# A change to a kernel

A Trainium2 kernel in Tile. Each change is traced through the code before it is run; then its result is given, and at the end why.

## The inputs

From the reference program:

~~~python
D_MODEL = 1024
BATCH = 1
SEQ = 1024
DEPTH = 1
EPS = 1e-6
N_BRANCH = 3
BRANCH_WIDTH = D_MODEL // 2
GLA_HEADS = 4
GLA_DV = BRANCH_WIDTH // GLA_HEADS
GLA_DK = GLA_DV // 2
GLA_RANK = 16
GLA_TAU = 16.0
GLA_CHUNK = 16
GLA_QK = GLA_HEADS * GLA_DK
GLA_V = GLA_HEADS * GLA_DV
SC_WIDTH = BRANCH_WIDTH
CONV_K = 3
DIL_PATTERNS = ((128, 1), (512, 4), (2048, 16))
DIL_GROUPS = len(DIL_PATTERNS)
DIL_HEADS = 4
DIL_HD = BRANCH_WIDTH // DIL_HEADS
DIL_W = DIL_GROUPS * DIL_HEADS * DIL_HD
DIL_BLOCK = 128
ROPE_THETA = 10000.0
D_FF = 2816
IN_SIZES = (GLA_QK, GLA_QK, GLA_V, GLA_V, GLA_RANK,
            SC_WIDTH, SC_WIDTH, SC_WIDTH,
            DIL_W, DIL_W, DIL_W)
IN_COLS = sum(IN_SIZES)
kernel_name = "hybrid_gated_gla_shortconv_dilated_attn"
_drawn_inputs = setup_inputs
def setup_inputs(seed: int = 0) -> dict:
    key = jax.random.key(seed)
    ks = jax.random.split(key, 24)
    f32 = jnp.float32
    def nrm(k, shape, scale):
        return jax.random.normal(k, shape, f32) * scale
    def gain(k, shape):
        return 1.0 + 0.02 * jax.random.normal(k, shape, f32)
    x = jax.random.normal(ks[0], (BATCH, SEQ, D_MODEL), f32)
    offset = jax.random.randint(ks[1], (BATCH, 1), 0, 4096, dtype=jnp.int32)
    positions = (offset + jnp.arange(SEQ, dtype=jnp.int32)[None, :]).astype(jnp.int32)
    return {
        "x": x,
        "positions": positions,
        "w_in": nrm(ks[2], (DEPTH, D_MODEL, IN_COLS), D_MODEL ** -0.5),
        "w_alpha_up": nrm(ks[3], (DEPTH, GLA_RANK, GLA_QK), GLA_RANK ** -0.5),
        "b_alpha": nrm(ks[4], (DEPTH, GLA_QK), 0.1),
        "gla_norm_g": gain(ks[5], (DEPTH, GLA_DV)),
        "sc_conv_w": nrm(ks[6], (DEPTH, CONV_K, SC_WIDTH), CONV_K ** -0.5),
        "w_gate": nrm(ks[7], (DEPTH, D_MODEL, N_BRANCH * D_MODEL), D_MODEL ** -0.5),
        "b_gate": nrm(ks[8], (DEPTH, N_BRANCH * D_MODEL), 0.02),
        "w_branch": nrm(ks[9], (DEPTH, N_BRANCH, BRANCH_WIDTH, D_MODEL), BRANCH_WIDTH ** -0.5),
        "w_mix_out": nrm(ks[10], (DEPTH, D_MODEL, D_MODEL), D_MODEL ** -0.5),
        "pre_mix_g": gain(ks[11], (DEPTH, D_MODEL)),
        "post_mix_g": gain(ks[12], (DEPTH, D_MODEL)),
        "pre_ffn_g": gain(ks[13], (DEPTH, D_MODEL)),
        "post_ffn_g": gain(ks[14], (DEPTH, D_MODEL)),
        "w_ff_gate": nrm(ks[15], (DEPTH, D_MODEL, D_FF), D_MODEL ** -0.5),
        "w_ff_up": nrm(ks[16], (DEPTH, D_MODEL, D_FF), D_MODEL ** -0.5),
        "ff_conv_w": nrm(ks[17], (DEPTH, CONV_K, D_FF), CONV_K ** -0.5),
        "ff_conv_b": nrm(ks[18], (DEPTH, D_FF), 0.02),
        "w_ff_down": nrm(ks[19], (DEPTH, D_FF, D_MODEL), D_FF ** -0.5),
    }
def setup_inputs(seed=0):
    import zlib
    import numpy as np
    out = dict(_drawn_inputs(seed))
    spreads = {}
    factors = {'b_alpha': 3.052,
     'gla_norm_g': 5.73,
     'b_gate': 8.0,
     'post_mix_g': 3.507,
     'pre_ffn_g': 3.299,
     'post_ffn_g': 4.964,
     'ff_conv_b': 4.892}
    for name, (base, spread) in spreads.items():
        noise = np.random.default_rng([zlib.crc32(name.encode()), seed]).standard_normal(out[name].shape)
        drawn = base * np.exp(spread * noise) if base else spread * noise
        out[name] = __import__('jax').numpy.asarray(drawn.astype(out[name].dtype))
    for name, factor in factors.items():
        out[name] = (out[name] * factor).astype(out[name].dtype)
    return out
~~~

## The kernel

This version passes the check below. Parts that the changes do not touch are left out, as marked.

~~~python
import math
from contextlib import ExitStack, nullcontext
import numpy as np
import concourse.bass as bass
from concourse import mybir
from concourse._compat import with_exitstack
F32 = mybir.dt.float32
F32R = mybir.dt.float32r
I32 = mybir.dt.int32
U8 = mybir.dt.uint8
AF = mybir.ActivationFunctionType
OP = mybir.AluOpType
T = 1024
D = 1024
FF = 2816
EPS = 1e-6
HD = 128
SCALE = HD ** -0.5
THETA = 10000.0
IN_COLS = 7696
COL_GQ, COL_GK, COL_GV, COL_GO, COL_A = 0, 256, 512, 1024, 1536
COL_SB, COL_SC, COL_SX = 1552, 2064, 2576
COL_DQ, COL_DK, COL_DV = 3088, 4624, 6160
NEG = -1.0e30
K_ID, K_MA, K_M2, K_INV = 0, 128, 384, 512
K_ALL = 513
M_ID, M_LV = 0, 128
M_ALL = 128 + 7 * 64
C_BG, C_SW, C_FW, C_FB, C_BA = 0, 24, 36, 102, 124
C_ALL = 126
# ... lines 31 to 48 left out
def two_pi_parts():
    parts, rest = [], 2.0 * math.pi
    for _ in range(5):
        e = math.floor(math.log2(rest))
        q = 2.0 ** (e - 5)
        v = math.floor(rest / q) * q
        parts.append(v)
        rest -= v
    parts.append(rest)
    return parts
@with_exitstack
def trunk(ctx: ExitStack, tc, x, positions, w_in, w_alpha_up, b_alpha, gla_norm_g, sc_conv_w,
# ... lines 61 to 63 left out
    V, S, G, PE = nc.vector, nc.scalar, nc.gpsimd, nc.tensor
    main = ctx.enter_context(tc.tile_pool(name="main", bufs=1))
    rawp = ctx.enter_context(tc.tile_pool(name="raw", bufs=3))
    wp = ctx.enter_context(tc.tile_pool(name="wp", bufs=2))
    sm = ctx.enter_context(tc.tile_pool(name="sm", bufs=2))
    psum = ctx.enter_context(tc.tile_pool(name="psum", bufs=1, space=bass.MemoryType.PSUM))
    dram = ctx.enter_context(tc.tile_pool(name="dram", bufs=1, space=bass.MemoryType.DRAM))
    def pt(tag, name):
        return psum.tile([128, 512], F32, name=name, tag=tag,
                         bufs={"g": 4, "s": 2, "t": 1, "o": 1}[tag])
    def slot(tag, shape, dt=F32, name=None):
        return main.tile(shape, dt, name=name or tag, tag=tag)
    d_sig = dram.tile([3 * D, T], F32, name="d_sig")
    d_ysc = dram.tile([512, T], F32, name="d_ysc")
    d_qk = dram.tile([2, 1536, T], F32, name="d_qk")
    d_gqk = dram.tile([512, T], F32, name="d_gqk")
    d_go = dram.tile([8, 128, 512], F32, name="d_go")
    d_v = dram.tile([3, T, 512], F32, name="d_v")
    d_x1 = dram.tile([T, D], F32, name="d_x1")
    d_act = dram.tile([FF, T], F32, name="d_act")
    d_st = [dram.tile([48, 128], F32, name=f"d_st{i}") for i in range(4)]
    d_c = [dram.tile([3, T], F32, name=f"d_c{i}") for i in range(4)]
    cst = main.tile([128, K_ALL], F32, name="cst")
# ... lines 87 to 90 left out
    mk = main.tile([128, M_ALL], U8, name="mk")
    identm = mk[:, :128]
    def row_bcast(dst, src, n, off=0):
        nc.sync.dma_start(dst, bass.AP(tensor=src.tensor, offset=src.offset + off, ap=[[0, 128], [1, n]]))
# ... lines 95 to 98 left out
    w_br2 = w_branch.rearrange("l b r c -> (l b r) c")
    w_mix2 = w_mix_out.rearrange("l r c -> (l r) c")
# ... lines 101 to 103 left out
    eps = main.tile([128, 1], F32, name="eps")
    V.memset(eps, EPS)
    S.activation(sm.tile([128, 1], F32, name="rq"), eps, AF.Sqrt)
    def rstd(ss, n, w=1):
        if w == 2:
            s1 = sm.tile([128, 1], F32, name="rs")
            V.tensor_tensor(s1, ss[:, :1], ss[:, 1:], op=OP.add)
            ss, w = s1, 1
        q = sm.tile([128, w], F32, name="rq")
        S.activation(q, ss, AF.Sqrt, bias=eps, scale=1.0 / n)
        v = sm.tile([128, w], F32, name="rv")
        V.tensor_scalar(v, ss, 1.0 / n, EPS, op0=OP.mult, op1=OP.add)
        r0 = sm.tile([128, w], F32, name="rr")
        V.reciprocal(r0, q)
        t = sm.tile([128, w], F32, name="rt")
# ... lines 119 to 124 left out
        r = sm.tile([128, w], F32, name="ro")
        V.tensor_tensor(r, r0, t, op=OP.mult)
        return r
    def split(h, l, src, eng=V):
        S.activation(h, src, AF.Copy)
        eng.tensor_tensor(l, src, h.bitcast(F32), op=OP.subtract)
    class W:
        pass
    def wload(aps, shape):
        raws = []
        for ap in aps:
            raws.append(rawp.tile([128, shape[0] // len(aps), shape[1]], F32, name="raw", tag="raw"))
            nc.sync.dma_start(raws[-1], ap)
        return raws
    def wunit(aps, shape, pool=None, raws=None, eng=V):
        u = W()
        a, n = shape
        if pool is None:
            u.h = wp.tile([128, a, n], F32R, name="wh", tag="wh")
            u.l = wp.tile([128, a, n], F32R, name="wl", tag="wl")
        else:
            u.h, u.l = pool
        step = a // len(aps)
        for i, ap in enumerate(aps):
            raw = raws[i] if raws else wload([ap], [step, n])[0]
            split(u.h[:, i * step:(i + 1) * step], u.l[:, i * step:(i + 1) * step], raw, eng)
        return u
    def cols_of(src, c0, n=256, k=8):
        v = src.rearrange("(k p) c -> p k c", p=128)
        h = k // 2
        return [v[:, :h, c0:c0 + n], v[:, h:k, c0:c0 + n]], [k, n]
    def wcols(src, c0, n=256, k=8):
        return wunit(*cols_of(src, c0, n, k))
    def gemm_row(ps, u, c0, kw, kx, xs, st, en):
        a, b = u.h[:, kw, c0:c0 + 128], u.l[:, kw, c0:c0 + 128]
        for h in range(2):
            PE.matmul(ps[h], a, xs[h][0][:, kx, :], start=st, stop=False)
        for h in range(2):
            PE.matmul(ps[h], a, xs[h][1][:, kx, :], start=False, stop=False)
        for h in range(2):
            PE.matmul(ps[h], b, xs[h][0][:, kx, :], start=False, stop=en)
    def gemm(wl_, c0, ks, xs, name):
        ps = [pt("g", f"{name}{h}") for h in range(2)]
        wh, wl = wl_
        nk = len(ks)
        for i, (kw, kx) in enumerate(ks):
            st, en = i == 0, i == nk - 1
            a = wh[:, kw, c0:c0 + 128]
            b = wl[:, kw, c0:c0 + 128]
            for h in range(2):
                PE.matmul(ps[h], a, xs[h][0][:, kx, :], start=st, stop=False)
            for h in range(2):
                PE.matmul(ps[h], a, xs[h][1][:, kx, :], start=False, stop=False)
            for h in range(2):
                PE.matmul(ps[h], b, xs[h][0][:, kx, :], start=False, stop=en)
        return ps
# ... lines 181 to 213 left out
    def seven(src, c0, B, Ts, tmp, dst, use):
# ... lines 215 to 219 left out
        for i in range(2):
            sets.append([wp.tile([128, 4, 4, 128], F32R, name=n, tag=n) for n in ("wh", "wl")])
# ... lines 222 to 224 left out
        G.tensor_tensor(s1, A21, A22, op=OP.add)
        split(*op(2), s1)
        G.tensor_tensor(s2, s1, A11, op=OP.subtract)
        split(*op(3), s2)
        G.tensor_tensor(s1, A12, s2, op=OP.subtract)
        split(*op(4), s1)
        G.tensor_tensor(A21, A11, A21, op=OP.subtract)
# ... lines 232 to 235 left out
        def prod(ps, a, b, first):
            for k in range(4):
                for n, (x, y) in enumerate(((0, 0), (0, 1), (1, 0))):
                    PE.matmul(ps, a[x][:, k], b[y][:, k], start=first and k == 0 and n == 0,
                              stop=k == 3 and n == 2, skip_group_check=not first)
        X, Y, Z = pt("g", "sX"), pt("s", "sY"), pt("g", "sZ")
# ... lines 242 to 246 left out
        V.tensor_tensor(c11, c11, Y, op=OP.add)
# ... lines 248 to 255 left out
        V.tensor_tensor(c12, c12, Z, op=OP.add)
        prod(X, op(5), tt(2), False)
        V.tensor_tensor(c22, c22, X, op=OP.add)
        use(0, 1, c12)
        use(1, 1, c22)
        def rest():
            prod(X, op(6), tt(3), False)
            use(1, 0, X)
        pending.append(rest)
    pending = []
    def last_product():
        while pending:
            pending.pop(0)()
    class Ring:
        def __init__(self, aps):
            self.aps, self.n = aps, 0
        def __call__(self, *_):
            self.n += 1
            return self.aps[(self.n - 1) % len(self.aps)]
    def halves_ring(tags=("t0", "t1", "t2")):
        ts = [slot(t, [128, 2, 512], name="ring") for t in tags]
        return Ring([t[:, i] for t in ts for i in range(2)])
    H = [[main.tile([128, 8, 512], F32R, name=f"H{h}{c}", tag=f"H{h}{c}") for c in "hl"] for h in range(2)]
    def to_channels(src, t, dst):
        hh, hl = dst[t // 4]
        c0 = (t % 4) * 128
        for q in range(2):
            p = pt("s", "tr")
            for k in range(4):
                PE.transpose(p[:, k * 128:(k + 1) * 128], src[:, (q * 4 + k) * 128:(q * 4 + k + 1) * 128], ident)
            pv = p.rearrange("p (k t) -> p k t", k=4)
            split(hh[:, q * 4:q * 4 + 4, c0:c0 + 128], hl[:, q * 4:q * 4 + 4, c0:c0 + 128], pv)
# ... lines 288 to 302 left out
    for t in range(8):
        xt = xg[t // 4][:, t % 4]
        ss = sm.tile([128, 1], F32, name="ss")
# ... lines 306 to 308 left out
        V.scalar_tensor_tensor(xt2, xt, r, gpre, op0=OP.mult, op1=OP.mult)
# ... lines 310 to 322 left out
    cols = main.tile([128, C_ALL], F32, name="cols")
# ... lines 324 to 326 left out
    ggl = main.tile([128, 128], F32, name="ggl")
    row_bcast(ggl, gla_norm_g, 128)
    wup = main.tile([32, 256], F32, name="wup")
# ... lines 330 to 333 left out
    TS = [slot(f"G{i}", [128, 2, 4, 512], F32R, name=f"T{i}") for i in range(4)]
    STMP = [fr[:, 3, :512], fr[:, 3, 512:]]
    def gate_out(dt):
        def use(i, l, c, to=None):
            d = dt + i
            o = to if to is not None else (ring() if (i, l) == (1, 0) else c)
            S.activation(o, c, AF.Sigmoid, bias=cols[:, C_BG + d:C_BG + d + 1])
            nc.sync.dma_start(d_sig[d * 128:(d + 1) * 128, l * 512:l * 512 + 512], o)
        return use
# ... lines 343 to 347 left out
        hs = lambda l: slice(l * 512, l * 512 + 512)
        def use_c(i, l, c):
            if (i, l) == (1, 0):
                S.activation(cx[1][:, hs(0)], c, AF.Copy)
        def use_x(i, l, c, jp=jp):
            V.tensor_tensor(cx[i][:, hs(l)], cx[i][:, hs(l)], c, op=OP.mult)
            if (i, l) in ((0, 1), (1, 0)):
                j = 2 * jp + i
                w = [cols[:, C_SW + 4 * a + j:C_SW + 4 * a + j + 1] for a in range(3)]
                S.activation(y[i], cx[i], AF.Copy, scale=w[2])
                V.scalar_tensor_tensor(y[i][:, 1:], cx[i][:, :T - 1], w[1], y[i][:, 1:], op0=OP.mult, op1=OP.add)
                V.scalar_tensor_tensor(y[i][:, 2:], cx[i][:, :T - 2], w[0], y[i][:, 2:], op0=OP.mult, op1=OP.add)
        def use_b(i, l, c, jp=jp):
            V.tensor_tensor(y[i][:, hs(l)], y[i][:, hs(l)], c, op=OP.mult)
            r = (2 * jp + i) * 128
            nc.sync.dma_start(d_ysc[r:r + 128, hs(l)], y[i][:, hs(l)])
# ... lines 364 to 368 left out
    pos = rawp.tile([128, T], I32, name="pos", tag="raw")
# ... lines 370 to 372 left out
    MAGIC = 1.5 * 2.0 ** 23
# ... lines 374 to 377 left out
    PI = 3.14159265
    V.tensor_scalar(nn, ang, PI, -2.0 * math.pi, op0=OP.is_gt, op1=OP.mult)
    V.tensor_tensor(ang, ang, nn, op=OP.add)
    V.tensor_scalar(nn, ang, -PI, 2.0 * math.pi, op0=OP.is_lt, op1=OP.mult)
    V.tensor_tensor(ang, ang, nn, op=OP.add)
# ... lines 383 to 391 left out
    DIL = (1, 4, 16)
    SW = Ring([fr[:, 2, :512], fr[:, 2, 512:]])
# ... lines 394 to 412 left out
    def gla_out(w):
        def use(i, l, c):
            o = ring() if (i, l) == (1, 0) else c
            if w == 0 or o is not c:
                S.activation(o, c, AF.Copy, scale=0.125 if w == 0 else 1.0)
            r = (2 * w + i) * 128
            nc.sync.dma_start(d_gqk[r:r + 128, l * 512:l * 512 + 512], o)
        return use
    seven(w_in2, COL_GQ, H, TS, STMP, ring, gla_out(0))
    seven(w_in2, COL_GK, H, TS, STMP, ring, gla_out(1))
    vops = Ring([wp.tile([128, 2, 4, 256], F32R, name=n, tag=n) for n in ("wh", "wl", "wh", "wl")])
    vsrc = [fr[:, i].rearrange("p (k c) -> p k c", k=4) for i in range(4)]
    vsrc = Ring(vsrc + [rawp.tile([128, 4, 256], F32, name="vsrc", tag="raw") for i in range(3)])
    vout = Ring([slot(t, [128, T], name="vout") for t in ("t0", "t1", "t2")])
    def seven_tok(g):
        v = w_in2.rearrange("(k p) c -> p k c", p=128)
        c0 = COL_DV + 512 * g
        A = {}
# ... lines 431 to 435 left out
        def op(src):
            o = vops()
            split(o[:, 0], o[:, 1], src)
            return o
        def add(o, a, b, how=OP.subtract):
            G.tensor_tensor(o, a, b, op=how)
            return o
        blk = lambda j, l: (H[l][0][:, 4 * j:4 * j + 4], H[l][1][:, 4 * j:4 * j + 4])
        tt = lambda i: (TS[i][:, 0], TS[i][:, 1])
        def prod(ps, a, b, first):
            for t in range(4):
                o = ps[t // 2][:, t % 2 * 256:t % 2 * 256 + 256]
                ts = slice(t * 128, t * 128 + 128)
                for k in range(4):
                    for n, (x, y) in enumerate(((0, 0), (1, 0), (0, 1))):
                        PE.matmul(o, b[y][:, k, ts], a[:, x, k], start=first and t % 2 == 0 and k == 0 and n == 0,
                                  stop=k == 3 and n == 2, skip_group_check=not first or t % 2 == 1)
        def copy(c, ps):
            for h in range(2):
                S.activation(c[:, h * 512:h * 512 + 512], ps[h], AF.Copy)
        def plus(c, ps):
            for h in range(2):
                V.tensor_tensor(c[:, h * 512:h * 512 + 512], c[:, h * 512:h * 512 + 512], ps[h], op=OP.add)
        def store(c, i, l):
            nc.sync.dma_start(d_v[g, l * 512:l * 512 + 512, i * 256:i * 256 + 256].rearrange("(t p) e -> p t e", p=128),
                              c.rearrange("p (t e) -> p t e", t=4))
        X = [pt("g", "vX") for h in range(2)]
# ... lines 463 to 466 left out
        Y = [pt("s", "vY") for h in range(2)]
# ... lines 468 to 470 left out
        Z = [pt("g", "vZ") for h in range(2)]
# ... lines 472 to 484 left out
        def rest():
            prod(X, o, tt(3), False)
            c21 = vout()
            copy(c21, X)
            store(c21, 1, 0)
# ... lines 490 to 494 left out
    PQ = slot("G1", [128, 4, T], name="gPQ")
    for j in range(4):
        nc.sync.dma_start(qk[:, j], d_gqk[j * 128:(j + 1) * 128])
    wa_raw = rawp.tile([128, 8, 16], F32, name="wa_raw", tag="raw")
    wa = rawp.tile([128, 8, 32], F32R, name="wa", tag="raw")
# ... lines 500 to 527 left out
    G.memset(PQ[:, 2:4], 0.0)
    gv = slot("G3", [128, 8, 512], name="gv")
    gsg = Ring([t[:, i] for t in (slot("t0", [128, 2, 512], name="sg0"), slot("t1", [128, 2, 512], name="sg1"))
                for i in range(2)])
    def tok_piece(u, name, tp):
        p = pt("g", name).rearrange("p (a c) -> p a c", a=2)
        for a in range(2):
            t = 2 * tp + a
            hh, hl = H[t // 4]
            cs = slice((t % 4) * 128, (t % 4) * 128 + 128)
            for k in range(8):
                PE.matmul(p[:, a], hh[:, k, cs], u.h[:, k], start=k == 0, stop=False)
                PE.matmul(p[:, a], hh[:, k, cs], u.l[:, k], start=False, stop=False)
                PE.matmul(p[:, a], hl[:, k, cs], u.h[:, k], start=False, stop=k == 7)
        return p
    def pieces():
# ... lines 544 to 548 left out
        for n in range(2):
            u = wcols(w_in2, COL_GO + n * 256)
            for tp in (2, 3, 0, 1):
                p = tok_piece(u, "gop", tp)
                sg = gsg()
                S.activation(sg, p.rearrange("p a c -> p (a c)"), AF.Silu)
                s4 = sg.rearrange("p (a e) -> p a e", e=128)
                G.tensor_tensor(s4, s4, ggl[:, None, :].to_broadcast([128, 4, 128]), op=OP.mult)
                nc.sync.dma_start(d_go[n * 4 + tp], sg)
                yield
    Sb = slot("G2", [128, 8, 4, 128], name="Sb")
    G.memset(Sb, 0.0)
    lv = slot("G4", [128, 4, T], name="lv")
    G.memset(lv, 0.0)
    qkf = qk.rearrange("p a t -> p (a t)")
    PQf = PQ.rearrange("p a t -> p (a t)")
    lvf = lv.rearrange("p a t -> p (a t)")
    def gla_diag():
        for bp in range(4):
            for w in range(2):
                bs = slice(w * 64, w * 64 + 64)
                p = pt("s", "gd").rearrange("p (c i) -> p c i", i=128)
                for c in range(4):
                    ts = slice((2 * bp + c // 2) * 128, (2 * bp + c // 2) * 128 + 128)
                    PE.matmul(p[:, c], qk[bs, 2 + c % 2, ts], qk[bs, c % 2, ts], start=True, stop=True)
                V.copy_predicated(Sb[:, 2 * bp:2 * bp + 2].rearrange("p b (a w) i -> p w (b a) i", w=2)[:, w],
                                  identm[:, None, :].to_broadcast([128, 4, 128]), p)
    def gla_level(l):
# ... lines 577 to 599 left out
        for bp in range(4):
            p = pt("s", "gs").rearrange("p (c i) -> p c i", i=128)
            for c in range(4):
                b, a = 2 * bp + c // 2, c % 2
                PE.matmul(p[:, c], ks[:, a, b * 128:b * 128 + 128],
                          lvf[:, (a * 8 + b) * 128:(a * 8 + b) * 128 + 128], start=True, stop=True)
            o = Sb[:, 2 * bp:2 * bp + 2].rearrange("p b h (n w s) -> p (b h) n w s", w=2, s=s)[:, :, :, 1]
            V.copy_predicated(o, m[:, None].to_broadcast([128, 8, 64 // s, s]),
# ... lines 608 to 613 left out
        for _ in range(2 if l else 3):
            next(more, None)
    for _ in more:
        pass
    def again(src, j, hi, lo, eng=V):
        raw = rawp.tile([128, T], F32, name="yr", tag="raw")
        nc.sync.dma_start(raw, src[j * 128:(j + 1) * 128])
        split(hi, lo, raw, eng)
    yh, yl, zh, zl = [main.tile([128, 4, T], F32R, name=f"y{t}", tag=t) for t in ("H0h", "H0l", "H1h", "H1l")]
    for j in range(4):
        again(d_ysc, j, zh[:, j], zl[:, j], G if j < 2 else V)
    b4 = slot("G4", [128, 4, T], name="dE")
    wps = Ring([wp.tile([128, 2, 4, 256], F32R, name=n, tag=n) for n in ("wh", "wl")])
    m01 = [wp.tile([128, 2, T], F32, name="m01", tag=n) for n in ("wh", "wl")]
    m01 = [t[:, i] for t in m01 for i in range(2)] + [b4[:, i] for i in range(4)]
    dec = sm.tile([128, 2, 8], F32, name="dec", bufs=1)
    S.activation(PQ[:, :2], PQ[:, :2], AF.Exp, scale=1.0 / 16.0)
# ... lines 631 to 642 left out
    ssg = sm.tile([128, 32], F32, name="ssg", bufs=1)
    state = None
    states = slot("t2", [128, 2, 2, 128], name="states")
    for b in range(8):
        po = [pt(tag, "go")[:, :256].rearrange("p (a e) -> p a e", a=2) for tag in "ot"]
        for h in range(4):
            bs = slice((h % 2) * 64, (h % 2) * 64 + 64)
            p = po[h % 2][:, h // 2]
            PE.matmul(p, Sb[:, b, h], gv[:, b, h * 128:h * 128 + 128], start=True, stop=b == 0)
            if b:
                PE.matmul(p, qk[bs, h // 2, b * 128:b * 128 + 128], state[bs, h // 2], start=False, stop=True)
        if b < 7:
            p2 = pt("s", "gst")[:, :256].rearrange("p (a e) -> p a e", a=2)
            for h in range(4):
                bs = slice((h % 2) * 64, (h % 2) * 64 + 64)
                PE.matmul(p2[bs, h // 2], kin[:, b, h * 64:h * 64 + 64], gv[:, b, h * 128:h * 128 + 128],
                          start=True, stop=True)
            new = states[:, b % 2]
            for a in range(2):
# ... lines 662 to 673 left out
    for n in range(2):
        for tp in range(4):
            sg = gsg()
            nc.sync.dma_start(sg, d_go[n * 4 + tp])
            y4 = gv[:, 2 * tp:2 * tp + 2, n * 256:n * 256 + 256].rearrange("p b (h e) -> p b h e", h=2)
            r4 = rg.rearrange("p (b h) -> p b h", h=4)[:, 2 * tp:2 * tp + 2, 2 * n:2 * n + 2]
            V.tensor_tensor(y4, y4, r4[:, :, :, None].to_broadcast([128, 2, 2, 128]), op=OP.mult)
            sgv = sg.rearrange("p (a c) -> p a c", a=2)
            G.tensor_tensor(sgv, sgv, gv[:, 2 * tp:2 * tp + 2, n * 256:n * 256 + 256], op=OP.mult)
            pT = pt("s", "yT")
# ... lines 684 to 687 left out
            split(yh[:, 2 * n:2 * n + 2, ts], yl[:, 2 * n:2 * n + 2, ts], pT.rearrange("p (h t) -> p h t", h=2))
    b0 = slot("G0", [128, 4, T], name="dA")
    b1 = slot("G1", [128, 4, T], name="dB")
    b2 = slot("G2", [128, 4, T], name="dC")
    b3 = slot("G3", [128, 4, T], name="dD")
    QK = Ring([b0[:, i] for i in range(4)] + [b1[:, i] for i in range(2)])
    VB = Ring([b2[:, i] for i in range(4)])
    OT = [b3[:, i] for i in range(4)] + [b1[:, i] for i in (2, 3)]
    SP = [slot(t, [128, 2, 512], name="sp") for t in ("t0", "t2")]
    SP = Ring([t[:, i] for t in SP for i in range(2)])
    PTs = slot("t1", [128, 2, 512], name="pts")
    def own(ap, g, h=None):
        return ap if g == 0 else ap.rearrange("p (m r) -> p r m", r=DIL[g])
    ORDER = [(j, g) for j in range(4) for g in (0, 1, 2)]
    qs, ks, vs = [[None] * 12 for _ in range(3)]
    def load_qk(n, w):
        j, g = ORDER[n]
        dst = QK()
        r = (g * 4 + j) * 128
        if g == 2 and w == 0:
            for h in range(2):
                nc.sync.dma_start(dst.rearrange("p (r h m) -> p h r m", h=2, r=16)[:, h],
                                  d_qk[w, r:r + 128, h * 512:h * 512 + 512].rearrange("p (r m) -> p r m", r=16))
        else:
            nc.sync.dma_start(dst, d_qk[w, r:r + 128])
        (qs, ks)[w][n] = dst
# ... lines 714 to 727 left out
    def keys(x, g, b0, b1):
        if g == 0:
            return x[:, b0 * 128:b1 * 128]
        if g == 1:
            return x.rearrange("p (h r m) -> p r h m", h=2, r=4)[:, b0 // 2, b0 % 2:b0 % 2 + b1 - b0]
        return x.rearrange("p (h r m) -> p r h m", h=2, r=16)[:, 2 * b0:2 * b0 + 2]
    stats = [None] * 4
    steps = {}
    def place(s):
        return (s // 4, s % 4, *ORDER[s // 4])
    def scores(s):
        n, bp, j, g = place(s)
        if s % 12 == 0:
            stats[j] = sm.tile([128, 48], F32, name="st", bufs=3)
# ... lines 742 to 746 left out
        for bb in range(2):
            b = 2 * bp + bb
            lo = 0 if prev[bb] else 128
            PE.matmul(ps[:, bb, lo:], q[:, b * 128:b * 128 + 128] if g == 2 else keys(q, g, b, b + 1), keys(k, g, b - 1 + lo // 128, b + 1), start=True, stop=True)
        for bb in range(2):
            b = 2 * bp + bb
# ... lines 753 to 757 left out
            nm = sm.tile([128, 1], F32, name="nm", bufs=4)
# ... lines 759 to 762 left out
    def turn(s):
        sb, prev = steps[s]
        pT = pt("to"[s % 2], "pT")
        parts = [(bb, w) for bb in range(2) for w in range(2) if w == 1 or prev[bb]]
        for i, (bb, w) in enumerate(parts):
            PE.transpose(pT[:, i * 128:i * 128 + 128], sb[:, bb, w * 128:w * 128 + 128], ident)
        S.activation(PTs[:, s % 2, :len(parts) * 128], pT[:, :len(parts) * 128], AF.Copy)
        steps[s] = parts, prev
    def values(s):
# ... lines 772 to 776 left out
        for i, (bb, w) in enumerate(parts):
            b = 2 * bp + bb
            c = (b % 4) * 128
            PE.matmul(po[:, c:c + 128], vs[n][:, b - 1 + w], PTs[:, s % 2, i * 128:i * 128 + 128],
                      start=w == 0 or not prev[bb], stop=w == 1)
        if bp % 2 == 1:
            ot = OT[j % 2 * 3 + g]
# ... lines 784 to 789 left out
    def combine(j):
# ... lines 791 to 797 left out
        R = RR[:, :768].rearrange("p (g s i) -> p g s i", g=3, s=2)
# ... lines 799 to 810 left out
        V.tensor_tensor(as_(M, 2), as_(M, 2), tok(2, 0), op=OP.max)
# ... lines 812 to 819 left out
        V.tensor_tensor(as_(Dn, 2), as_(Dn, 2), tok(2, 1), op=OP.add)
# ... lines 821 to 829 left out
        E = V if j == 3 else G
        for g in range(3):
            if g == 2 and j == 3:
                break
            E.tensor_tensor(ot[g], ot[g], cbs[g], op=OP.mult)
# ... lines 835 to 848 left out
    def branch_unit(b, dp):
        u = W()
        o = wps()
        u.h, u.l = o[:, 0], o[:, 1]
        late = b == 2 and dp == 1
        raw = late_raw if late else rawp.tile([128, 4, 256], F32, name="raw", tag="raw")
        late or nc.sync.dma_start(raw, w_br2[b * 512:b * 512 + 512].rearrange("(k p) c -> p k c", p=128)[:, :, dp * 256:dp * 256 + 256])
        split(u.h, u.l, raw, V if b == 1 and dp < 2 or b == 2 and dp < 2 else G)
        return u
    EARLY = 20
    PACE = [1] * 16 + [0, 1] * 16
    STEP = ("pe",)
    ALL = ("pe", "v", "s", "g", "d")
    FINAL = "c p 0 p x c 1 p y p c c c p p 2 c p p c p p c z c c c c"
    units, sigs = {}, {}
    def ahead(i):
        if i < 24 and i not in sigs:
            b, d = (1, 0, 2)[i // 8], i % 8
            if d % 2 == 0:
                units[i // 2] = branch_unit(b, d // 2)
            sigs[i] = SG() if b == 2 else rawp.tile([128, T], F32, name="sg", tag="raw")
            nc.sync.dma_start(sigs[i], d_sig[b * D + d * 128:b * D + (d + 1) * 128])
    def proj(i0, X, first):
        for d in range(8):
            i = i0 + d
            b = (1, 0)[i // 8]
            ahead(i)
            u, sg = units[i // 2], sigs[i]
            ps = [pt("g", f"p{b}{h}") for h in range(2)]
            for k in range(4):
                gemm_row(ps, u, d % 2 * 128, k, k, X, k == 0, k == 3)
                if k == 1 and i < 15:
                    ahead(i + 1)
                if k < 3:
                    yield
            o = m01[d] if first else sg
            for h in range(2):
                hs = slice(h * 512, h * 512 + 512)
                V.tensor_tensor(o[:, hs], sg[:, hs], ps[h], op=OP.mult)
            if not first:
                (V if d == 7 else G).tensor_tensor(m01[d], m01[d], sg, op=OP.add)
            yield
    places = {}
    def filler():
        yield from proj(0, halves_of(zh, zl), True)
        t = [main.tile([128, 4, T], F32, name=f"c{t}", tag=t) for t in ("H1h", "H1l")]
        places["cb"] = [t[0][:, i] for i in range(2)]
        places["rr"] = t[0][:, 2]
        places["vt"] = t[0][:, 3]
        places["yd"] = [t[1][:, i] for i in range(4)]
        yield from proj(8, halves_of(yh, yl), False)
    rest = filler()
    for i in range(EARLY):
        with tc.issue_after(ins.ins) if i else nullcontext():
            next(rest)
    for n in range(2):
# ... lines 905 to 907 left out
    ENGINES = dict(pe=mybir.EngineType.PE, v=V.engine, s=S.engine, g=G.engine, d=nc.sync.engine)
    last = {}
    def queued(f, *a, on=("pe",)):
        n0 = len(nc.cur_bb.bb.instructions)
        with ExitStack() as es:
            for e in on:
                if e in last:
                    es.enter_context(tc.issue_after(last[e]))
            f(*a)
        for i in nc.cur_bb.bb.instructions[n0:]:
            for e in on:
                if i.engine == ENGINES[e]:
                    last[e] = i
    queued(scores, 0)
    queued(scores, 1)
    queued(next, rest)
    queued(scores, 2)
    queued(next, rest)
    queued(turn, 0)
    sums = []
    for s in range(48):
        if s < 47:
            queued(turn, s + 1, on=STEP)
        if PACE[s]:
            queued(next, rest, None, on=STEP)
        if s + 3 < 48:
            queued(scores, s + 3, on=STEP)
        queued(values, s, on=STEP)
        for _ in range(PACE[s] - 1):
            queued(next, rest, None, on=STEP)
        n = s // 4 + 2
        if s % 4 == 0 and n < 12:
            load_qk(n, 0)
            load_qk(n, 1)
            load_v(n)
        if s % 12 == 11:
            sums.append(combine(s // 12))
        if sums and places and s < 47:
            queued(next, sums[0], None, on=STEP)
            if sums[0].gi_frame is None:
                sums.pop(0)
    SG = Ring([b1[:, 0], b1[:, 1], slot("t1", [128, T], name="m2"), slot("t2", [128, T], name="m2")])
    late_raw = slot("t0", [128, 4, 256], name="raw")
    nc.sync.dma_start(late_raw, w_br2[1024:1536].rearrange("(k p) c -> p k c", p=128)[:, :, 256:512])
    dh = slot("G0", [128, 4, T], F32R, name="dh")
    dl = slot("G2", [128, 4, T], F32R, name="dl")
    X2 = halves_of(dh, dl)
    for c in sums[:-1]:
        for _ in c:
            pass
    done = sums[-1]
    for what in FINAL.split():
        if what == "c":
            queued(next, done, None, on=ALL)
        elif what == "p":
            queued(next, rest, None, on=ALL)
        elif what in "xyz":
            queued(ahead, 16 + "xyz".index(what), on=ALL)
        else:
            i = int(what)
            queued(split, dh[:, i], dl[:, i], places["yd"][i], on=ALL)
    for _ in rest:
        raise ValueError
    Mg = [[main.tile([128, 8, 512], F32R, name=f"M{h}{c}", tag=f"H{h}{c}") for c in "hl"] for h in range(2)]
    def merge(d, ps, what=(0, 1)):
        m = sigs[16 + d]
        for i in what:
            for h in range(2):
                hs = slice(h * 512, h * 512 + 512)
                if i == 0:
                    V.tensor_tensor(m[:, hs], m[:, hs], ps[h], op=OP.mult)
                else:
                    V.tensor_tensor(m[:, hs], m[:, hs], m01[d][:, hs], op=OP.add)
                    split(Mg[h][0][:, d], Mg[h][1][:, d], m[:, hs])
    ahead(19)
    first = [[pt(t, "p2") for t in tags] for tags in ("gg", "gg", "ss", "to")]
    for ks_ in (range(3), range(3, 4)):
        for d in range(4):
            for k in ks_:
                gemm_row(first[d], units[8 + d // 2], d % 2 * 128, k, k, X2, k == 0, k == 3)
            if ks_[0] == 3:
                merge(d, first[d], (0,))
    for d in range(4):
        merge(d, None, (1,))
        ahead(20 + d)
    for d in range(4, 8):
        ps = gemm((units[8 + d // 2].h, units[8 + d // 2].l), d % 2 * 128, [(k, k) for k in range(4)], X2, "p2")
        merge(d, ps)
    v = w_mix2.rearrange("(k p) c -> p k c", p=128)
    mixw = [[None, None], [None, None]]
    def mix_unit(n, i, tag=None):
        pool = None
        if tag:
            w = slot(tag, [128, 2, 4, 512], F32R, name="mw")
            pool = w[:, 0], w[:, 1]
        mixw[n][i] = wunit([v[:, 4 * i + 2 * j:4 * i + 2 * j + 2, n * 512:n * 512 + 512] for j in range(2)], [4, 512],
                           pool=pool)
    mix_unit(0, 0)
    mix_unit(0, 1, "G3")
    mix_unit(1, 0)
    mix_unit(1, 1, "G4")
    gb = slot("G2", [128, 4, T], name="gb")
    row_bcast(gb[:, 0], post_mix_g, D)
    row_bcast(gb[:, 1], pre_ffn_g, D)
    F = [None, None]
    def mix_tile(t):
        hh, hl = Mg[t // 4]
        cs = slice((t % 4) * 128, (t % 4) * 128 + 128)
        ps = [pt("g", "mx") for n in range(2)]
        for n, k in [(n, k) for n in range(2) for k in range(8)]:
            wh, wl = mixw[n][k // 4].h[:, k % 4], mixw[n][k // 4].l[:, k % 4]
            PE.matmul(ps[n], hh[:, k, cs], wh, start=k == 0, stop=False)
            PE.matmul(ps[n], hh[:, k, cs], wl, start=False, stop=False)
            PE.matmul(ps[n], hl[:, k, cs], wh, start=False, stop=k == 7)
        return ps
    def norms(t, ps):
# ... lines 1024 to 1026 left out
        ss2 = sm.tile([128, 2], F32, name="ss2")
# ... lines 1028 to 1034 left out
        V.tensor_tensor(x1, x1, xt, op=OP.add)
        nc.sync.dma_start(d_x1[t * 128:(t + 1) * 128], x1)
        ss = sm.tile([128, 1], F32, name="ss")
        S.activation(h2, x1, AF.Square, accum_out=ss)
        r = rstd(ss, D)
        V.scalar_tensor_tensor(h2, x1, r, gb[:, 1], op0=OP.mult, op1=OP.mult)
        return h2
    def into_channels(t, h2):
        if t == 0:
            F[0] = [slot("G0", [128, 8, 512], F32R, name="F0h"), slot("G1", [128, 8, 512], F32R, name="F0l")]
        if t == 4:
            F[1] = [main.tile([128, 8, 512], F32R, name=f"F1{c}", tag=f"H0{c}") for c in "hl"]
        to_channels(h2, t, F)
    ps = mix_tile(0)
    for t in range(8):
        h2 = norms(t, ps)
        if t < 7:
            ps = mix_tile(t + 1)
        into_channels(t, h2)
    NCH = 11
    fb = slot("G2", [128, 4, T], name="fb")
    FT = [slot(t, [128, 2, 4, 512], F32R, name="FT") if t[0] == "G" else
          main.tile([128, 2, 4, 512], F32R, name="FT", tag=t) for t in ("H1h", "H1l", "G4", "G3")]
    def conv(ft, y, ps, hs=(0, 1)):
        w = [cols[:, C_FW + 22 * a + ft:C_FW + 22 * a + ft + 1] for a in range(3)]
        for h in hs:
            yy = y[:, h * 512:h * 512 + 512]
            S.activation(yy, ps[h], AF.Copy, scale=w[2])
            V.scalar_tensor_tensor(yy[:, 1:], ps[h][:, :511], w[1], yy[:, 1:], op0=OP.mult, op1=OP.add)
            V.scalar_tensor_tensor(yy[:, 2:], ps[h][:, :510], w[0], yy[:, 2:], op0=OP.mult, op1=OP.add)
            if h:
                V.scalar_tensor_tensor(yy[:, :1], ps[0][:, 511:], w[1], yy[:, :1], op0=OP.mult, op1=OP.add)
                V.scalar_tensor_tensor(yy[:, :2], ps[0][:, 510:], w[0], yy[:, :2], op0=OP.mult, op1=OP.add)
            S.activation(yy, yy, AF.Gelu_apprx_tanh, bias=cols[:, C_FB + ft:C_FB + ft + 1])
# ... lines 1069 to 1071 left out
    def gate_or_value(c, h, ps):
        f = c % 2
        if c < 2:
            pg[f][h] = ps
            conv(f, ys[f], pg[f], (h,))
        else:
            hs = slice(h * 512, h * 512 + 512)
            V.tensor_tensor(ys[f][:, hs], ys[f][:, hs], ps, op=OP.mult)
            if h:
                nc.sync.dma_start(d_act[f * 128:(f + 1) * 128], ys[f])
    gemm_by_part(first, F, "fg", 512, gate_or_value, [["g", "g", "t", "o"]] * 2)
    block_sums(F, fb, FT)
    ring = halves_ring()
    yring = Ring([fb[:, i] for i in (0, 1, 3)])
    STMP = [fb[:, 2, :512], fb[:, 2, 512:]]
    for c in range(1, NCH):
        got = {}
        y = [yring(), yring()]
        def use_g(i, l, ap, c=c, y=y, got=got):
            got[i, l] = ap
            if (i, l) in ((0, 1), (1, 0)):
                conv(2 * c + i, y[i], (got[i, 0], got[i, 1]))
        def use_u(i, l, ap, c=c, y=y):
            hs = slice(l * 512, l * 512 + 512)
            V.tensor_tensor(y[i][:, hs], y[i][:, hs], ap, op=OP.mult)
            if (i, l) in ((0, 1), (1, 0)):
                r = (2 * c + i) * 128
                nc.sync.dma_start(d_act[r:r + 128], y[i])
        seven(w_fg2, c * 256, F, FT, STMP, ring, use_g)
        seven(w_fu2, c * 256, F, FT, STMP, ring, use_u)
    last_product()
    acc = [main.tile([128, 2, 4, 512], F32, name="acc", tag=t) for t in ("H1h", "H1l")]
    C11, C12, C21, C22 = [t[:, i] for t in acc for i in range(2)]
    srcs = []
    for t in ("G0", "G1", "H0h"):
        u = slot(t, [128, 2, 2, 2, 512], name="src")
        srcs.append([u[:, i] for i in range(2)])
    tmps = [slot(t, [128, 2, 512], name="tmp") for t in ("t0", "t1", "t2")]
    pairs = Ring([(*u, t[:, 0], t[:, 1]) for u, t in zip(srcs, tmps)])
    places = [wp.tile([128, 4, 512], F32R, name=n, tag=n) for n in ("wh", "wl")]
    fb = slot("H0l", [128, 2, 4, 512], F32R, name="ops")
    places += [fb[:, i] for i in range(2)]
    places += [wp.tile([128, 4, 512], F32R, name=n, tag=n) for n in ("wh", "wl")]
    for t in ("G2", "G4", "G3"):
        fb = slot(t, [128, 2, 4, 512], F32R, name="ops")
        places += [fb[:, i] for i in range(2)]
    places = Ring(places)
    gpost = rawp.tile([128, D], F32, name="gpost", tag="raw")
    row_bcast(gpost, post_ffn_g, D)
    last_x1, order, taken = [], [], {}
    LEAD = 3
    behind = []
    def finish(t, ys):
        xt = rawp.tile([128, D], F32, name="x1r", tag="raw") if t < 4 else last_x1[t - 4]
        nc.sync.dma_start(xt, d_x1[t * 128:(t + 1) * 128])
        ss2 = sm.tile([128, 2], F32, name="ss2")
        for n in (1, 0):
            S.activation(pt("t", "sq"), ys[n], AF.Square, accum_out=ss2[:, n:n + 1])
        r = rstd(ss2, D, 2)
        for n in range(2):
            ns = slice(n * 512, n * 512 + 512)
            V.scalar_tensor_tensor(ys[n], ys[n], r, gpost[:, ns], op0=OP.mult, op1=OP.mult)
            (V if t >= 6 else G).tensor_tensor(ys[n], ys[n], xt[:, ns], op=OP.add)
            nc.sync.dma_start(out2[t * 128:(t + 1) * 128, ns], ys[n])
    def down(cs, first, last):
# ... lines 1137 to 1144 left out
        def operands(i, j):
            a, b, s, t = src[j]
            a11, a21, a12, a22 = a[:, 0, 0], a[:, 0, 1], a[:, 1, 0], a[:, 1, 1]
            b11, b12, b21, b22 = b[:, 0, 0], b[:, 0, 1], b[:, 1, 0], b[:, 1, 1]
            def sub(o, x, y, eng=G, op=OP.subtract):
                if eng is not G:
                    eng.tensor_tensor(o, x, y, op=op)
                    return
                with tc.issue_after(behind[0].ins) if behind else nullcontext():
                    behind[:] = [eng.tensor_tensor(o, x, y, op=op)]
            eb = V if first else G
            if i == 1:
# ... lines 1157 to 1176 left out
        def product(i):
            ops = []
            order.append(i)
            for j in range(n):
                o = places()
                for x, p in enumerate(operands(i, j)):
                    with tc.issue_after(taken[order[-1 - LEAD]].ins) if len(order) > LEAD and order[-1 - LEAD] in taken else nullcontext():
                        split(o[:, 2 * x], o[:, 2 * x + 1], p)
                ops.append(o)
            return ops
        def tile(ps, ops, t, start):
            ts = slice(t * 128, t * 128 + 128)
            for j, o in enumerate(ops):
                for x, (a, b) in enumerate(((0, 2), (0, 3), (1, 2))):
                    PE.matmul(ps, o[:, a, ts], o[:, b], start=start and j == 0 and x == 0,
                              stop=j == n - 1 and x == 2, skip_group_check=not start)
        def into(c, t, ps, fresh=False):
            if first and fresh:
                return S.activation(c[:, t], ps, AF.Copy)
            return V.tensor_tensor(c[:, t], c[:, t], ps, op=OP.add)
        if last:
            last_x1[:] = [src[j][i][:, f].rearrange("p a t -> p (a t)") for j in range(2) for f in (1, 0) for i in range(2)][:4]
        X = [pt("g", "fX") for t in range(4)]
        side = lambda: [pt(tag, "fZ") for tag in ("s", "s", "t", "o")]
        o = product(1)
        for t in range(4):
            tile(X[t], o, t, True)
            taken[1] = into(C11, t, X[t], True)
        o = product(2)
        Y = side()
        for t in range(4):
            tile(Y[t], o, t, True)
            taken[2] = into(C11, t, Y[t])
        o = product(5)
        Z = side()
        for t in range(4):
            tile(Z[t], o, t, True)
            taken[5] = into(C22, t, Z[t], True)
        o = product(6)
        for t in range(4):
            tile(X[t], o, t, False)
            taken[6] = into(C12, t, X[t], True)
        o = product(3)
        for t in range(4):
            tile(Z[t], o, t, False)
            taken[3] = into(C12, t, Z[t])
            if last:
                finish(t, (C11[:, t], C12[:, t]))
        o7, o4 = product(7), product(4)
        def p7(t):
            tile(X[t], o7, t, False)
            taken[7] = into(C22, t, X[t])
        p7(0)
        for t in range(4):
            if t < 3:
                p7(t + 1)
            tile(X[t], o4, t, False)
            taken[4] = into(C21, t, X[t], True)
            if last:
                finish(4 + t, (C21[:, t], C22[:, t]))
    down([0, 1], True, False)
    down([2, 3, 4], False, False)
    down([5, 6, 7], False, False)
    down([8, 9, 10], False, True)
_INS = ['x', 'positions', 'w_in', 'w_alpha_up', 'b_alpha', 'gla_norm_g', 'sc_conv_w', 'w_gate', 'b_gate',
        'w_branch', 'w_mix_out', 'pre_mix_g', 'post_mix_g', 'pre_ffn_g', 'post_ffn_g',
        'w_ff_gate', 'w_ff_up', 'ff_conv_w', 'ff_conv_b', 'w_ff_down']
_OUTS = [((1, 1024, 1024), 'float32')]
def kernel(**inputs):
# ... lines 1246 to 1252 left out
    for name, a in given:
        arrays[f"in_{name}_dram"] = a
        args.append(nc.dram_tensor(f"in_{name}_dram", a.shape, mybir.dt.from_np(a.dtype), kind="ExternalInput").ap())
    for i, (shape, dtype) in enumerate(_OUTS):
        dt = mybir.dt.from_np(np.dtype(dtype))
        args.append(nc.dram_tensor(f"out_{i}_dram", shape, dt, kind="ExternalOutput").ap())
    with _tile.TileContext(nc) as tc:
        trunk(tc, *args)
    r = _run(nc, [arrays], core_ids=[0])
    return r.results[0]["out_0_dram"]
~~~

## The check

Each version is built for the chip and then run in the instruction-level simulator with its race detector on. The run must end, and the outputs must be finite and agree with the reference within bounds. A version can fail by a data race, a semaphore race, a deadlock, NaN or inf, wrong values, a read of memory that it has not written, or a refusal by the build. The simulator fills memory that was never written with NaN and refuses most reads of bytes that still belong to an earlier tile. Tile gives a tile its slot at its first write; tiles of one tag take their slots in the order in which the code first writes them, while other ready work may be reordered; a deadlock over slots is found when the kernel is built. The race detector takes semaphore waits and drains, with what follows from them, as order. Queue order serves between TensorE's matmuls and transposes, except in the row-tile case below; on another engine it does not order a compute instruction's write after an earlier compute instruction's read, whatever the distance. It also counts as data races, when nothing orders them, two engines on one PSUM bank and 32-partition quadrant, reads included; two matmuls from different row tiles of one tiling mode into one bank and quadrant; and two Pool instructions in which different Q7 cores both read or both write the same 16 partitions, the cores being counted from each operand's start partition. A wait on an engine's compute instruction covers its earlier compute instructions. Most reads of SBUF or PSUM bytes last written under another tensor's name are refused, padding included.

## Change 1, to the kernel above

~~~diff
--- before.py
+++ after.py
@@ -859,7 +859,7 @@
     PACE = [1] * 16 + [0, 1] * 16
     STEP = ("pe",)
     ALL = ("pe", "v", "s", "g", "d")
-    FINAL = "c p 0 p x c 1 p y p c c c p p 2 c p p c p p c z c c c c"
+    FINAL = "c p 0 p x c 1 p y p c c c p p 2 c p p c p p z c c c c c"
     units, sigs = {}, {}
     def ahead(i):
         if i < 24 and i not in sigs:
@@ -886,7 +886,7 @@
                 hs = slice(h * 512, h * 512 + 512)
                 V.tensor_tensor(o[:, hs], sg[:, hs], ps[h], op=OP.mult)
             if not first:
-                (V if d == 7 else G).tensor_tensor(m01[d], m01[d], sg, op=OP.add)
+                G.tensor_tensor(m01[d], m01[d], sg, op=OP.add)
             yield
     places = {}
     def filler():
@@ -948,7 +948,7 @@
                 sums.pop(0)
     SG = Ring([b1[:, 0], b1[:, 1], slot("t1", [128, T], name="m2"), slot("t2", [128, T], name="m2")])
     late_raw = slot("t0", [128, 4, 256], name="raw")
-    nc.sync.dma_start(late_raw, w_br2[1024:1536].rearrange("(k p) c -> p k c", p=128)[:, :, 256:512])
+    queued(nc.sync.dma_start, late_raw, w_br2[1024:1536].rearrange("(k p) c -> p k c", p=128)[:, :, 256:512], on=ALL)
     dh = slot("G0", [128, 4, T], F32R, name="dh")
     dl = slot("G2", [128, 4, T], F32R, name="dl")
     X2 = halves_of(dh, dl)
@@ -977,9 +977,15 @@
                 if i == 0:
                     V.tensor_tensor(m[:, hs], m[:, hs], ps[h], op=OP.mult)
                 else:
-                    V.tensor_tensor(m[:, hs], m[:, hs], m01[d][:, hs], op=OP.add)
+                    (G if d < 5 else V).tensor_tensor(m[:, hs], m[:, hs], m01[d][:, hs], op=OP.add)
                     split(Mg[h][0][:, d], Mg[h][1][:, d], m[:, hs])
-    ahead(19)
+    v = w_mix2.rearrange("(k p) c -> p k c", p=128)
+    mixw = [[None, None], [None, None]]
+    late, early = [[wp.tile([128, 4, 512], F32R, name=n, tag=n) for n in ("wh", "wl")] for _ in range(2)]
+    def mix_unit(n, i, pool, eng):
+        mixw[n][i] = wunit([v[:, 4 * i + 2 * j:4 * i + 2 * j + 2, n * 512:n * 512 + 512] for j in range(2)], [4, 512],
+                           pool=pool, eng=eng)
+    queued(ahead, 19, on=ALL)
     first = [[pt(t, "p2") for t in tags] for tags in ("gg", "gg", "ss", "to")]
     for ks_ in (range(3), range(3, 4)):
         for d in range(4):
@@ -987,25 +993,23 @@
                 gemm_row(first[d], units[8 + d // 2], d % 2 * 128, k, k, X2, k == 0, k == 3)
             if ks_[0] == 3:
                 merge(d, first[d], (0,))
-    for d in range(4):
-        merge(d, None, (1,))
-        ahead(20 + d)
+                if d == 1:
+                    queued(ahead, 20, on="d")
+    mw = slot("G3", [128, 2, 4, 512], F32R, name="mw")
+    with tc.issue_after(last["d"]):
+        mix_unit(0, 1, (mw[:, 0], mw[:, 1]), G)
+        for d in range(4):
+            merge(d, None, (1,))
+            if d < 3:
+                ahead(21 + d)
+        mix_unit(0, 0, early, G)
     for d in range(4, 8):
         ps = gemm((units[8 + d // 2].h, units[8 + d // 2].l), d % 2 * 128, [(k, k) for k in range(4)], X2, "p2")
         merge(d, ps)
-    v = w_mix2.rearrange("(k p) c -> p k c", p=128)
-    mixw = [[None, None], [None, None]]
-    def mix_unit(n, i, tag=None):
-        pool = None
-        if tag:
-            w = slot(tag, [128, 2, 4, 512], F32R, name="mw")
-            pool = w[:, 0], w[:, 1]
-        mixw[n][i] = wunit([v[:, 4 * i + 2 * j:4 * i + 2 * j + 2, n * 512:n * 512 + 512] for j in range(2)], [4, 512],
-                           pool=pool)
-    mix_unit(0, 0)
-    mix_unit(0, 1, "G3")
-    mix_unit(1, 0)
-    mix_unit(1, 1, "G4")
+        if d == 5:
+            mw = slot("G1", [128, 2, 4, 512], F32R, name="mw")
+            mix_unit(1, 1, (mw[:, 0], mw[:, 1]), V)
+    mix_unit(1, 0, late, V)
     gb = slot("G2", [128, 4, T], name="gb")
     row_bcast(gb[:, 0], post_mix_g, D)
     row_bcast(gb[:, 1], pre_ffn_g, D)
~~~

### Trace

1. The hunks, in order.
 - `FINAL`: the third `z` moves one token earlier, before a `c`. It touches the order of `ahead(18)` and one `combine` step.
 - `proj`: `m01[d] += sg` for d = 7 goes from V to G. SBUF only.
 - `late_raw` load: wrapped in `queued(..., on=ALL)`, tag `t0`.
 - `merge`: the `m01` add goes to G for d < 5. `v`, `mixw` and `mix_unit` move up, and `late` and `early` are created from `wp` tags `wh`/`wl`. `ahead(19)` is queued.
 - Stage-2 loop: `ahead(20)` is called at d == 1 of the second pass; `ahead(21 + d)` follows the add of d = 0..2. The mix units move: (0,1) to `G3` before the adds, (0,0) to `early` after them, (1,1) to `G1` after d == 5 (it was `G4`), (1,0) to `late` after d = 7.

2. `FINAL` tokens. The old list and the new one hold the same number of `c`, `p`, `x`, `y`, `z` and digits; only `z` and `c` swap. `ahead(18)` takes `SG()` entry 2, which is `t1`, and builds its unit because d = 2 is even. The tile behind `t1` is new, so its first write waits for the release of `pts`. The `combine` body is partly left out, but the change is order only, and data dependences follow program order. Nothing fails on printed lines.

3. `G.tensor_tensor(m01[d], m01[d], sg, op=OP.add)`: m01[7] is `b4[:, 3]` and sg is a `raw` tile, both in SBUF. The Trainium skill's PSUM page bars GpSimd from PSUM only, so the operands are legal. The same holds for the add in `merge`: `m` and `m01[d]` are SBUF; the multiply by `ps[h]` stays on V.

4. `queued(ahead, 20, on="d")`: iterating the string "d" gives one key. `last["d"]` exists because `queued(..., on=ALL)` has already traced sync DMAs. `tc.issue_after(last["d"])` therefore gets an instruction of the same kind that `queued` already passes.

5. Tags `wh`/`wl`, two slots each. At this point they hold the two `wps` tiles (units) and the two `m01` tiles (m01[0..3]). `early` is first written after the adds d = 0..3, the last readers of m01[0..3], so those slots come free. `late` is first written after d = 7, when the last readers of `wps` are in the program. `late` is created before `early`, but a slot is given at first write and the code writes `early` first. No wait runs backwards.

6. `G3`: the earlier tile is `b3`, used through `OT`. Its last readers are in `combine(3)`, and `FINAL` ends with the last `c`. The new write stands after that. It closes.

7. The `SG` ring. `SG = Ring([b1[:, 0], b1[:, 1], t1, t2])` has four entries. Calls: i = 16 gives b1[0], 17 gives b1[1], 18 gives t1, 19 gives t2, and 20 gives b1[0] again. Does anyone still need sigs[16] when `ahead(20)` loads d_sig into b1[0]?
 - At d = 0 of the second pass, `merge(0, first[0], (0,))` puts gate times product into m = sigs[16] = b1[0].
 - At d = 1, `queued(ahead, 20, on="d")` issues `nc.sync.dma_start(sigs[20], ...)` into b1[0].
 - Later `merge(0, None, (1,))` takes `m = sigs[16 + d]`, still b1[0], and adds m01[0].
 In program order the add reads the gate of row tile 20. The previous code called `ahead(20 + d)` after `merge(d, None, (1,))`. The trips after it fail alike: `ahead(21)` fills b1[1] before `merge(1, None, (1,))`, `ahead(22)` fills t1 before merge 2, `ahead(23)` fills t2 before merge 3. Mg rows 0..3 then hold a bare sigmoid plus m01. Then `merge(4)` finds b1[0] with m01[0] added in. These are ordered, finite accesses: no race or NaN, wrong values if the kernel gets to run.

8. `G1` for `mix_unit(1, 1, ...)`. `merge(5)` is the last user of b1 (sigs[21] = b1[1]; 22 and 23 are t1 and t2), so the new `mw` can take the slot after d == 5. Who takes `G1` next? `into_channels` at t == 0 is untouched: `slot("G0", ..., name="F0h"), slot("G1", ..., name="F0l")`. Pool `main` has bufs = 1, so F0l waits for the release of `mw`. `mixw[1][1]` is read by `mix_tile(t)` for every t, with n = 1 and k = 4..7, up to t = 7.
 Previously `G1` was free here, with the weights in G3 and G4, so this wait did not exist.

9. Can `mix_tile(7)` finish without F0l being written? The chain is:
 - F0l's first write is the `l` half of `split` in `to_channels(h2, 0, F)`, reading the PSUM tile `p = pt("s", "tr")`.
 - Tag "s" has two slots, and the two q passes of t = 0 take both. Each stays held until its subtract into F0l runs.
 - The transposes for t = 1 need an "s" slot, so h2 of t = 1 cannot be consumed, nor that of t = 2, 3, 4.
 - `mix_tile(7)` takes two "g" slots of four. Those come from `mix_tile(5)`, released only when `norms(5)` has read them.
 - `norms(5)` needs working space while h2 of t = 1..4 are held. Where h2 lies is in lines left out. `raw` has three slots, and t0, t1, t2 are one slot each; five 4 KiB tiles alive at once would be needed just to reach `norms(5)`, beside x1 and xt.
 Reordering of ready work helps only while buffers last. With a depth of three, `norms(4)` stops, `mix_tile(6)` and `mix_tile(7)` never issue, `mw` is never released and F0l never gets its slot: a cycle over slots, which the build reports.

10. Remaining: F1 in H0h/H0l waits on `mix_tile(3)`, which precedes it. `FT` on G4 follows everything and is now freer. No other new access stands out.

11. Weighing: the ring overwrite of step 7 is certain on every schedule but shows only once the outputs are compared. The `G1` wait of steps 8 and 9 is met earlier, at the build, and its only uncertainty is how many h2 tiles the unseen lines keep. Three or fewer per tag is what the pools suggest. Forecast: a deadlock over the slot of `G1` between `mw` and F0l; if the buffers were deep enough, wrong values instead.

Verdict before the run: it deadlocks (chance of passing: 2 in 100).

### Result

The version deadlocked.

~~~text
DeadlockException: Deadlock detected!
Tile wh_10358 (needed by I-10362, InstActivation from kernel.py::129) is waiting for a slot of tag 'wh' (without tag= or offset=, a tile's tag is its name) of pool 'wp' (bufs=2); all of that tag's slots are held by wh_9215, wh_9217.
Tile raw_10374 (needed by I-10375, InstDMACopy from kernel.py::137) is waiting for a slot of tag 'raw' (without tag= or offset=, a tile's tag is its name) of pool 'raw' (bufs=3); all of that tag's slots are held by raw_10360, raw_10364, raw_10370.
Tile src_13283 (needed by I-13300, InstDMACopy from kernel.py::1148) is waiting for a slot of tag 'G0' of pool 'main' (bufs=1); all of that tag's slots are held by F0h_9678.
Tile F0l_9679 (needed by I-9686, InstTensorTensor from kernel.py::130) is waiting for a slot of tag 'G1' of pool 'main' (bufs=1); all of that tag's slots are held by mw_9453.
Tile tr_9781 (needed by I-9782, InstMatmult from kernel.py::285) is waiting for a slot of tag 's' of pool 'psum' (bufs=2); all of that tag's slots are held by tr_9680, tr_9687.
Tile h2_9899 (needed by I-9900, InstActivation from kernel.py::1034) is waiting for a slot of tag 't2' of pool 'main' (bufs=1); all of that tag's slots are held by h2_9697.
Tile xt_9997 (needed by I-9998, InstDMACopy from kernel.py::1029) is waiting for a slot of tag 't0' of pool 'main' (bufs=1); all of that tag's slots are held by xt_9896.
Tile mx_10034 (needed by I-10036, InstMatmult from kernel.py::1023) is waiting for a slot of tag 'g' of pool 'psum' (bufs=4); all of that tag's slots are held by mx_9832, mx_9833, mx_9933, mx_9934.
If the tiles on a line above must be live at the same time, raise bufs= for their tag or give some of them another tag.
  line 1263, in kernel: with _tile.TileContext(nc) as tc:
~~~

## Trying a fix

Steps 8 and 9 found the build fault: `F0l_9679` waits for `G1`, held by `mw_9453`, while `mx_10034`, `h2_9899` and `tr_9781` stop the tiles that would free it. Step 7's overwrite of `sigs[16]` lies behind it; a fifth buffer cures that.

~~~diff
--- before.py
+++ after.py
@@ -947,6 +947,6 @@
             if sums[0].gi_frame is None:
                 sums.pop(0)
-    SG = Ring([b1[:, 0], b1[:, 1], slot("t1", [128, T], name="m2"), slot("t2", [128, T], name="m2")])
     late_raw = slot("t0", [128, 4, 256], name="raw")
+    SG = Ring([b1[:, 0], b1[:, 1]] + [slot(t, [128, T], name="m2") for t in ("t1", "t2", "t0")])
     queued(nc.sync.dma_start, late_raw, w_br2[1024:1536].rearrange("(k p) c -> p k c", p=128)[:, :, 256:512], on=ALL)
     dh = slot("G0", [128, 4, T], F32R, name="dh")
@@ -1007,5 +1007,5 @@
         ps = gemm((units[8 + d // 2].h, units[8 + d // 2].l), d % 2 * 128, [(k, k) for k in range(4)], X2, "p2")
         merge(d, ps)
-        if d == 5:
+        if d == 6:
             mw = slot("G1", [128, 2, 4, 512], F32R, name="mw")
             mix_unit(1, 1, (mw[:, 0], mw[:, 1]), V)
@@ -1046,5 +1046,5 @@
     def into_channels(t, h2):
         if t == 0:
-            F[0] = [slot("G0", [128, 8, 512], F32R, name="F0h"), slot("G1", [128, 8, 512], F32R, name="F0l")]
+            F[0] = [slot("G0", [128, 8, 512], F32R, name="F0h"), slot("G4", [128, 8, 512], F32R, name="F0l")]
         if t == 4:
             F[1] = [main.tile([128, 8, 512], F32R, name=f"F1{c}", tag=f"H0{c}") for c in "hl"]
@@ -1059,5 +1059,5 @@
     fb = slot("G2", [128, 4, T], name="fb")
     FT = [slot(t, [128, 2, 4, 512], F32R, name="FT") if t[0] == "G" else
-          main.tile([128, 2, 4, 512], F32R, name="FT", tag=t) for t in ("H1h", "H1l", "G4", "G3")]
+          main.tile([128, 2, 4, 512], F32R, name="FT", tag=t) for t in ("H1h", "H1l", "G1", "G3")]
     def conv(ft, y, ps, hs=(0, 1)):
         w = [cols[:, C_FW + 22 * a + ft:C_FW + 22 * a + ft + 1] for a in range(3)]
~~~

`F0l` in `G4` waits only for `merge(7)`, and `FT` in `G1` follows the mix weights. `late_raw` is split in `ahead(18)`, so `t0` can take gate 20; gates 21, 22 and 23 reuse buffers of gates 16, 17 and 18 after their merges. Gate 22 keeps `b1` until `merge(6)`, hence `d == 6`. No space is added. Left-out users of `G1`, `G4` or `t0`, and the new queue edges, are the remaining risk. Chance of passing: 85 in 100.

The patched version passed the check.

The pass confirms the swap of `G1` and `G4` and the fifth gate buffer together; no hunk was tested alone, and the patched version was not run on a chip. It cures the fault; the `G1` weights now load one row tile later, at `d == 6`. "waits only for `merge(7)`" is false: `b4` holds m01[4..7], so `merge(4)` to `merge(6)` read it too.

## Why change 1 failed

The rule, from the message and the code, is that a tile whose tag's slots are all held waits until a holder's accesses, reads and writes, are done; in a tag with one slot, the next tile's first write must not be something that any of them needs.

Before the change the weights of `mix_unit(1, 1)` sat in `G4`, where `FT` came next, and the merges freed `G1` for F0l.

On a chip. The build stops while the instructions are being ordered, so no program exists and nothing reaches a chip.

The trace in hindsight. Steps 8 and 9 decided it, and the message confirms the wait on `G1` and the two held `s` slots.

Step 9: "With a depth of three, `norms(4)` stops, `mix_tile(6)` and `mix_tile(7)` never issue" is false in its count. By the id spacing, `h2_9899` of `norms(3)` waits on the `t2` slot of `norms(1)`, and `mix_tile(5)` already lacks `g` slots. The depth was a guess over left-out lines, and step 11's "Three or fewer" repeats it. Step 6 also rests on the left-out `combine`. Step 1's "the third `z`" is false, though harmless: `FINAL` holds one `z`.

Step 7's overwrite of b1[0] holds in the code, but no run showed it, since the build stopped first. The patched version lacks it: gate 20 goes to `t0`, and each later gate reuses a buffer whose merge comes earlier in the code.

To carry over. When a change moves a long-lived tile to another single-slot tag, find the next tile of that tag and check that its first write does not have to come before the moved tile's last access, following the waits through every buffer between them.
